# A change to a kernel

A Trainium2 kernel in Tile for eight cores. Each change is traced through the code before it is run; then its result is given, and at the end why.

## The inputs

From the reference program:

~~~python
D_MODEL = 1024
BATCH = 1
SEQ = 1024
DEPTH = 1
GRID_W = 64
CTX_LEN = 256
N_MIXERS = 2
N_MOD = 6
NORM_EPS = 1e-6
NA_HEADS = 16
NA_HEAD_DIM = D_MODEL // NA_HEADS
NA_WIN_H = 8
NA_WIN_W = 16
HY_FILTER_WIDTH = 64
HY_EMB_DIM = 33
HY_BANDS = (HY_EMB_DIM - 1) // 2
HY_SHORT_WIDTH = 3
HY_DECAY_TARGET = 1e-2
HY_SHORT_DECAY_PCT = 0.3
HY_LONG_DECAY_PCT = 1.5
D_FF = 2816
FFN_CONV_WIDTH = 3
kernel_name = 'hybrid_na_hyena_diffusion_block'
~~~

The reference program's inputs, by name, type and shape, before any split over the cores:

~~~text
x: bfloat16 [1, 1024, 1024]
c: bfloat16 [1, 1024]
ctx: bfloat16 [1, 256, 1024]
c_ctx: bfloat16 [1024]
l0_w_mod: bfloat16 [1024, 6144]
l0_b_mod: bfloat16 [6144]
l0_norm1: bfloat16 [1024]
l0_norm2: bfloat16 [1024]
l0_na_w_qkv: bfloat16 [1024, 3072]
l0_na_q_gain: bfloat16 [64]
l0_na_k_gain: bfloat16 [64]
l0_na_rpb: bfloat16 [16, 15, 31]
l0_na_w_o: bfloat16 [1024, 1024]
l0_ffn_w_up: bfloat16 [1024, 5632]
l0_ffn_conv_w: bfloat16 [3, 2816]
l0_ffn_conv_b: bfloat16 [2816]
l0_ffn_w_down: bfloat16 [2816, 1024]
l1_w_mod: bfloat16 [1024, 6144]
l1_b_mod: bfloat16 [6144]
l1_norm1: bfloat16 [1024]
l1_norm2: bfloat16 [1024]
l1_hy_w_in: bfloat16 [1024, 3072]
l1_hy_b_in: bfloat16 [3072]
l1_hy_short_w: bfloat16 [3, 3072]
l1_hy_short_b: bfloat16 [3072]
l1_hy_f_w1: bfloat16 [33, 64]
l1_hy_f_b1: bfloat16 [64]
l1_hy_f_w2: bfloat16 [64, 64]
l1_hy_f_b2: bfloat16 [64]
l1_hy_f_w3: bfloat16 [64, 64]
l1_hy_f_b3: bfloat16 [64]
l1_hy_f_wout: bfloat16 [64, 2048]
l1_hy_f_freq: bfloat16 [64]
l1_hy_d_bias: bfloat16 [1024]
l1_hy_w_out: bfloat16 [1024, 1024]
l1_hy_b_out: bfloat16 [1024]
l1_ffn_w_up: bfloat16 [1024, 5632]
l1_ffn_conv_w: bfloat16 [3, 2816]
l1_ffn_conv_b: bfloat16 [2816]
l1_ffn_w_down: bfloat16 [2816, 1024]
~~~

## The kernel

This version passes the check below. Parts that the changes do not touch are left out, as marked.

~~~python
import numpy as np
import ml_dtypes
from concourse import act_sets, mybir
import concourse.bass as bass
F32 = mybir.dt.float32
BF = mybir.dt.bfloat16
H16 = mybir.dt.float16
ALU = mybir.AluOpType
AF = mybir.ActivationFunctionType
AX = mybir.AxisListType
ET = mybir.EngineType
G8 = [list(range(8))]
CORES = ("core_a", "core_b", "hbm")
D = 1024
KC0 = [0, 8, 24, 40]
NKC = [23, 31, 31, 24]
KR0 = [0, 4]
NKR = [11, 12]
MSK = {0: 0, 1: 1, 2: 1, 3: 2}
NEG = 1.0e30
EPS = 1e-6
def input_shard_spec():
    return {
        "c": (None, CORES),
        "c_ctx": (CORES,),
        "l0_w_mod": (CORES, None),
        "l0_na_rpb": (CORES, None, None),
        "l0_ffn_conv_w": (None, CORES),
        "l0_ffn_conv_b": (CORES,),
    }
def _masks():
    m = np.zeros((128, 6, 12 * 31), np.float32)
    for g in range(2):
# ... lines 34 to 41 stand in the diff
                kc = KC0[j] + np.arange(nc_)
                ok = ((kr >= r0) & (kr < r0 + 8))[:, None] & ((kc >= c0) & (kc < c0 + 16))[None, :]
                m[p, g * 3 + q3, : nk * nc_] = np.where(ok, 0.0, NEG).reshape(-1)
    return m.astype(ml_dtypes.bfloat16)
def kernel(tc, ins, outs):
    nc = tc.nc
    import contextlib
    with contextlib.ExitStack() as es:
        cp = es.enter_context(tc.tile_pool(name="const", bufs=1))
        wp = es.enter_context(tc.tile_pool(name="work", bufs=2))
        pp = es.enter_context(tc.tile_pool(name="psum", bufs=2, space=bass.MemoryType.PSUM))
        def T(shape, dt, name, tag=None):
            return cp.tile(shape, dt, name=name, tag=tag or name)
        es.enter_context(tc.manual_schedule(engines={ET.PE, ET.Activation, ET.DVE, ET.SP}))
        def mm_tile():
            return pp.tile([128, 512], F32, tag="mm", name="mm")
        def tp_tile():
            return pp.tile([128, 1024], H16, tag="tp", name="tp")
        def s_tile():
            return pp.tile([128, 1024], F32, tag="S", name="S")
        DEP = mybir.DependencyInfo(mybir.DependencyClass.Sync, mybir.DependencyReason.DATA)
# ... lines 63 to 122 stand in the diff
                for h in range(2):
# ... lines 124 to 166 stand in the diff
        cvr = T([4, 352], BF, "cvr")
        nc.sync.dma_start(out=cvr[0:3, :], in_=ins["l0_ffn_conv_w"][:, :])
        nc.sync.dma_start(out=cvr[3:4, :], in_=ins["l0_ffn_conv_b"][:].unsqueeze(0))
# ... lines 170 to 200 stand in the diff
        nc.vector.tensor_copy(vecT[:], vps2[:, 0:32])
# ... lines 202 to 207 stand in the diff
        nc.vector.tensor_reduce(m1s[:].rearrange("p k c -> p (k c)"), m1all[:].rearrange("p r f -> p f r"), AX.X, ALU.add)
# ... lines 209 to 333 stand in the diff
        nc.vector.tensor_tensor(qkg[:], gT32[:, 0:1], gT32[:, 1:2], ALU.mult)
# ... lines 335 to 357 stand in the diff
        m2s = T([128, 32], F32, "m2s")
        b2T = T([128, 32], F32, "b2T")
        md = {}
        def mod2():
            mps = mm_tile()
            for ch in range(32):
                nc.tensor.matmul(mps[:, ch:ch + 1], wm2[:, ch * 128:(ch + 1) * 128], sc[:, 0:1], start=True, stop=True)
            md["m2"] = nc.vector.tensor_copy(m2[:], mps[:, 0:32])
            with tc.collective(replica_groups=G8, shared_outs=[m2all[:]], sems=1) as cc:
                (rs,) = cc.sems
                n = cc.remote_dma_broadcast_einops(m2all[:], m2[:], remote_sem=rs, repeat="R p f -> S p R f")
                cc.wait_inc(rs, n, acquire=[m2all[:]])
        def mod2_b():
            tpb = pp.tile([128, 1024], BF, tag="tp", name="tpb")
            nc.tensor.transpose(tpb[:, 0:32], b2[:], identb[0:32, 0:32])
            nc.vector.tensor_copy(b2T[:], tpb[:, 0:32])
            nc.vector.tensor_reduce(m2s[:], m2all[:].rearrange("p r f -> p f r"), AX.X, ALU.add)
            nc.vector.tensor_tensor(m2s[:], m2s[:], b2T[:], ALU.add)
# ... lines 376 to 383 stand in the diff
            for k in range(8):
                nc.tensor.transpose(tpb[:, k * 128:(k + 1) * 128], xo[:, k * 128:(k + 1) * 128], identb[:])
            nc.vector.tensor_copy(xoT[:], tpb[:].rearrange("p (k r) -> p k r", k=8))
        wo = T([128, 8, D], BF, "wo", "wo")
        wup = T([128, 8, 2, 352], BF, "wup")
        wdA = T([128, 3, 3, D], BF, "wdA", "big1")
        wdB = T([128, 3, 3, D], BF, "wdB")
        wdC = T([128, 3, D], BF, "wdC", "wqkv")
        wdD = T([128, 3, D], BF, "wdD", "wdD")
        wdn = [wdB[:, 0], wdB[:, 1], wdB[:, 2], wdD[:], wdA[:, 0], wdA[:, 1], wdA[:, 2], wdC[:]]
        def load_wo():
            for i in range(4):
                after(nc.sync.dma_start(out=wo[:, 2 * i:2 * i + 2, :], in_=ins["l0_na_w_o"].rearrange("(k p) f -> p k f", p=128)[:, 2 * i:2 * i + 2, :]), md["m2"])
        def load_wup():
# ... lines 398 to 404 stand in the diff
        kT3 = kT[:, 0:1024].rearrange("p (r c) -> p r c", c=64)
        oTs = [T([128, 8, 64], H16, f"oTs{g}") for g in range(2)]
        oTr = [T([128, 8, 64], H16, f"oTr{g}") for g in range(2)]
        units = [(g, j, h) for g in range(2) for j in range(4) for h in range(2)]
        st = {}
        def geo(u):
            g, j, h = units[u]
            nr, ncl = NKR[g], NKC[j]
            n = 256 + nr * ncl
            nb0 = min(nr, 256 // ncl)
            off = 256 - nb0 * ncl
            chunks = [(0, 128), (128, 128)]
            for i in range(3):
                chunks.append((256 + 4 * i * ncl, min(4, nr - 4 * i) * ncl))
            return g, j, h, nr, ncl, n, nb0, off, chunks
        def at_s(p):
            Ss = [s_tile(), s_tile()]
            for piece in range(3):
                for hh in range(2):
# ... lines 424 to 430 stand in the diff
                        nc.tensor.matmul(S[:, off + 256:512], lhs, kT3[hp, KR0[g]:KR0[g] + nb0, KC0[j]:KC0[j] + ncl], start=True, stop=True)
                    elif nr > nb0:
                        nc.tensor.matmul(S[:, 512:512 + (nr - nb0) * ncl], lhs, kT3[hp, KR0[g] + nb0:KR0[g] + nr, KC0[j]:KC0[j] + ncl], start=True, stop=True)
            for hh in range(2):
                u = 2 * p + hh
                g, j, h, nr, ncl, n, nb0, off, chunks = geo(u)
                sb = wp.tile([128, 640], F32, tag="sb", name="sb", bufs=2)
                mx = wp.tile([128, 1], F32, tag="mx", name="mx", bufs=4)
                nc.vector.tensor_tensor_reduce(sb[:, 0:n], Ss[hh][:, off:off + n], Bt[g, MSK[j], h][:], 1.0, 3.0e38, ALU.add, ALU.min, mx[:])
                P = Pst[u % 4]
                st["exp", u] = nc.scalar.activation(P[:, 0:n], sb[:, 0:n], AF.Exp, bias=mx[:, 0:1], scale=-1.0)
                st[u] = P
        def at_t(u):
            g, j, h, nr, ncl, n, nb0, off, chunks = geo(u)
            P = st[u]
            tp = tp_tile()
            for ci, (c0, w) in enumerate(chunks):
                nc.tensor.transpose(tp[:, ci * 128:(ci + 1) * 128], P[:, c0:c0 + 128], ident)
            PT = wp.tile([128, 640], H16, tag="PT", name="PT", bufs=4)
            if u % 4 == 3:
                nc.scalar.copy(PT[:], tp[:, 0:640])
            else:
                nc.vector.tensor_copy(PT[:], tp[:, 0:640])
            st[u] = PT
        def at_v(u):
            g, j, h, nr, ncl, n, nb0, off, chunks = geo(u)
            PT = st[u]
            if h == 0:
                st["o", g, j] = mm_tile()
            ops = st["o", g, j]
            o = ops[:, h * 65:(h + 1) * 65]
            for ci, (c0, w) in enumerate(chunks):
                rhs = vctx[:, ci, h, :] if ci < 2 else V2[0:w, KR0[g] // 4 + ci - 2, j, h * 65:(h + 1) * 65]
                nc.tensor.matmul(o, PT[0:w, ci * 128:(ci + 1) * 128], rhs, start=(ci == 0), stop=(ci == 4))
            if h == 1:
                o3 = ops[:, 0:130].rearrange("p (h d) -> p h d", h=2)
                rc = wp.tile([128, 2, 1], F32, tag="rc", name="rc")
                nc.vector.reciprocal(rc[:], o3[:, :, 64:65])
                on = wp.tile([128, 2, 64], H16, tag="on", name="on")
                nc.vector.tensor_tensor(on[:], o3[:, :, 0:64], rc[:].broadcast_to([128, 2, 64]), ALU.mult)
                st["on", g, j] = on
# ... lines 472 to 478 stand in the diff
                (rs,) = cc.sems
                n = cc.remote_dma_broadcast_einops(oTr[g][:], oTs[g][:], remote_sem=rs, rearrange="R P S F -> S P R F")
                cc.wait_inc(rs, n, acquire=[oTr[g][:]])
        x1T = [T([128, 8, 64], F32, f"x1T{g}") for g in range(2)]
        h2 = [T([128, 8, 64], H16, f"h2_{g}") for g in range(2)]
        h2t = T([128, 2, 8, 512], H16, "h2t", "xin")
        h2all = [h2t[:, g] for g in range(2)]
        def oproj_a(g, half):
            if half == 0:
                st["sq", g] = wp.tile([128, 8, 64], BF, tag="w2", name="sq2", bufs=4)
                st["xA", g] = wp.tile([128, 8, 64], F32, tag="w2", name="x1A", bufs=4)
            ps3 = mm_tile()[:, 0:256].rearrange("p (j r) -> p j r", j=4)
            x1 = x1T[g]
            hs = slice(4 * half, 4 * half + 4)
            for j in range(4):
                for s in range(8):
                    jj = 4 * half + j
                    nc.tensor.matmul(ps3[:, j, :], wo[:, s, jj * 128:(jj + 1) * 128], oTr[g][:, s, :], start=(s == 0), stop=(s == 7))
            for j in range(4):
                jj = 4 * half + j
                nc.vector.scalar_tensor_tensor(x1[:, jj, :], ps3[:, j, :], G1[:, jj:jj + 1], xoT[:, jj, g * 64:(g + 1) * 64], ALU.mult, ALU.add)
            nc.scalar.activation(st["sq", g][:, hs, :], x1[:, hs, :], AF.Square)
            nc.gpsimd.tensor_tensor(st["xA", g][:, hs, :], x1[:, hs, :], A2[:, hs].unsqueeze(2).broadcast_to([128, 4, 64]), ALU.mult)
        def oproj_b(g):
            pn = st["pn", g] = mm_tile()
            for j in range(8):
                nc.tensor.matmul(pn[0:64, 0:1], st["sq", g][:, j, :], ones[:], start=(j == 0), stop=(j == 7))
            r2 = st["r2", g] = wp.tile([64, 1], F32, tag="r2", name="r2")
            nc.vector.tensor_scalar(r2[:], pn[0:64, 0:1], 1.0 / D, EPS, ALU.mult, ALU.add)
            nc.gpsimd.tensor_tensor(r2[:], r2[:], mhalf[0:64, 0:1], ALU.pow)
        def oproj_c(g):
            pn = st["pn", g]
            nc.tensor.matmul(pn[:, 64:128], st["r2", g][:, 0:1].broadcast_to([64, 128]), identf[:], start=True, stop=True)
            xr = wp.tile([128, 8, 64], F32, tag="w2", name="xr", bufs=4)
            nc.vector.tensor_tensor(xr[:], st["xA", g][:], pn[:, 64:128].unsqueeze(1).broadcast_to([128, 8, 64]), ALU.mult)
            nc.vector.tensor_tensor(h2[g][:], xr[:], SH2.unsqueeze(2).broadcast_to([128, 8, 64]), ALU.add)
            with tc.collective(replica_groups=G8, shared_outs=[h2all[g]], sems=1) as cc:
                (rs,) = cc.sems
                n = cc.remote_dma_broadcast_einops(h2all[g], h2[g][:].rearrange("p k r -> p (k r)"), remote_sem=rs, repeat="R p f -> S p R f")
                cc.wait_inc(rs, n, acquire=[h2all[g]])
        gT = [T([128, 3, 512], BF, f"gT{g}", ("mk", "gT1")[g]) for g in range(2)]
        gTr = [T([128, 8, 3, 64], BF, f"gTr{g}", f"wm{g + 1}") for g in range(2)]
# ... lines 521 to 528 left out
        def up_mm(g, t, i):
            hv = h2all[g].rearrange("p s (k r) -> p s k r", k=8)
            n = 128 if t < 2 else 96
            if i == 1:
                st["up", t] = s_tile()
            o = st["up", t][0:n, 512 * (1 - i):512 * (2 - i)]
            for k in range(8):
                nc.tensor.matmul(o, wup[:, k, i, t * 128:t * 128 + n], hv[:, :, k, :], start=(k == 0), stop=(k == 7))
        def up_ev(g, t):
            n = 128 if t < 2 else 96
            ps = st["up", t]
            pg, pa = ps[0:n, 0:512], ps[0:n, 512:1024]
            tt = wp.tile([128, 512], F32, tag="w2", name="tt", bufs=4)
            tv = tt[0:n, :]
            first = nc.scalar.activation(tv, pg, AF.Identity, bias=CB[0:n, t:t + 1], scale=CW[0:n, t, 1:2])
            nc.vector.scalar_tensor_tensor(tv[:, 1:512], pg[:, 0:511], CW[0:n, t, 0:1], tv[:, 1:512], ALU.mult, ALU.add)
            nc.vector.scalar_tensor_tensor(tv[:, 0:511], pg[:, 1:512], CW[0:n, t, 2:3], tv[:, 0:511], ALU.mult, ALU.add)
# ... lines 546 to 549 left out
            else:
                nc.vector.scalar_tensor_tensor(tv[:, 0:1], edge[0:n, t, 2:3], CW[0:n, t, 0:1], tv[:, 0:1], ALU.mult, ALU.add)
            ge = wp.tile([128, 512], F32, tag="w2", name="ge", bufs=4)
            nc.scalar.activation(ge[0:n, :], tv, AF.Gelu)
            m = 511 if g == 0 else 512
            nc.vector.tensor_tensor(gT[g][0:n, t, 0:m], pa[:, 0:m], ge[0:n, 0:m], ALU.mult)
            return first
        def up_edge():
            hv = h2all[1].rearrange("p s (k r) -> p s k r", k=8)
            pe = mm_tile()
            for t in range(3):
                n = 128 if t < 2 else 96
                for k in range(8):
                    nc.tensor.matmul(pe[0:n, t:t + 1], wup[:, k, 1, t * 128:t * 128 + n], hv[:, 0, k, 0:1], start=(k == 0), stop=(k == 7))
            nc.vector.tensor_copy(edge[:, 0:2, 3], pe[:, 0:2])
            nc.vector.tensor_copy(edge[0:96, 2, 3:4], pe[0:96, 2:3])
            e = wp.tile([128, 3], F32, tag="e", name="e")
            nc.vector.tensor_tensor(e[:], edge[:, :, 3], CW[:, :, 2], ALU.mult)
            nc.vector.tensor_tensor(e[:], e[:], edge[:, :, 0], ALU.add)
            e2 = wp.tile([128, 3], F32, tag="e2", name="e2")
            nc.scalar.activation(e2[:], e[:], AF.Gelu)
            nc.vector.tensor_tensor(gT[0][:, :, 511], e2[:], edge[:, :, 1], ALU.mult)
        def exchange_g(g):
            with tc.collective(replica_groups=G8, shared_outs=[gTr[g][:]], sems=1) as cc:
                (rs,) = cc.sems
                n = cc.remote_dma_broadcast_einops(gTr[g][:], gT[g][:].rearrange("p t (s f) -> p t s f", s=8), remote_sem=rs,
                                                   rearrange="R P t S F -> S P R t F")
                cc.wait_inc(rs, n, acquire=[gTr[g][:]])
        fin = [T([64, D], BF, f"fin{g}", ("xo", "Tall")[g]) for g in range(2)]
        finr = [T([64, 8, D], BF, f"finr{g}", ("wo", "xin")[g]) for g in range(2)]
        def down(g, parts):
            for j0, nj in parts:
                ps = mm_tile()
                ps3 = ps[:, 0:nj * 64].rearrange("p (j r) -> p j r", j=nj)
# ... lines 584 to 592 left out
                ob = wp.tile([128, nj, 64], BF, tag="w2", name="ob", bufs=4)
                for j in range(nj):
                    jj = j0 + j
                    nc.vector.scalar_tensor_tensor(ob[:, j, :], ps3[:, j, :], G2[:, jj:jj + 1], x1T[g][:, jj, :], ALU.mult, ALU.add)
# ... lines 597 to 599 left out
        def finish():
            if not pend:
                return
            g, j0, nj, ob = pend.pop()
            w = nj * 128
            tp = pp.tile([64, 1024], BF, tag="tp", name="tpo")
            for j in range(nj):
                nc.tensor.transpose(tp[:, j * 128:(j + 1) * 128], ob[:, j, :], identb[:])
            c0 = j0 * 128
            fs = fin[g][:, c0:c0 + w]
            nc.vector.tensor_copy(fs, tp[:, 0:w])
            ff = finr[g][:].rearrange("p s d -> p (s d)")[:, finpos[g]:finpos[g] + 8 * w]
            finpos[g] += 8 * w
            fr = ff.rearrange("p (s d) -> p s d", s=8)
            with tc.collective(replica_groups=G8, shared_outs=[fr], sems=1) as cc:
                (rs,) = cc.sems
                n = cc.remote_dma_broadcast_einops(fr, fs, remote_sem=rs, repeat="R p f -> S p R f")
                cc.wait_inc(rs, n, acquire=[fr])
            nc.sync.dma_start(out=outs[0][0, g * 512:(g + 1) * 512, c0:c0 + w].rearrange("(s p) d -> p s d", p=64), in_=fr)
        NP = len(units) // 2
        def attn_step(i):
            if i < NP:
                at_s(i)
            if 0 <= i - 1 < NP:
                at_t(2 * i - 2)
                at_t(2 * i - 1)
            if 0 <= i - 2 < NP:
                at_v(2 * i - 4)
                at_v(2 * i - 3)
            if 0 <= i - 3 < NP:
# ... lines 630 to 660 stand in the diff
                oproj_a(0, 0)
            if i == 8:
                oproj_a(0, 1)
            if i == 9:
                oproj_b(0)
                oproj_c(0)
        exchange_o(1)
        wps = s_tile()
        for i in range(16):
            nc.tensor.matmul(wps[:, 0:256], ident, idf[:], start=True, stop=True)
        nc.scalar.activation(warm[:], warm[:], AF.Gelu)
        oproj_a(1, 0)
        oproj_a(1, 1)
        up_mm(0, 0, 1)
        up_mm(0, 0, 0)
        oproj_b(1)
        f0 = up_ev(0, 0)
        up_mm(0, 1, 1)
        oproj_c(1)
        up_mm(0, 1, 0)
        for s in range(3, 6):
            load_wdn(s, f0)
        up_ev(0, 1)
        up(0, 2)
        up_edge()
        exchange_g(0)
# ... lines 687 to 695 left out
~~~

## The check

Each version is built for the chip and then run in the instruction-level simulator with its race detector on. The run must end, and the outputs must be finite and agree with the reference within bounds. A version can fail by a data race, a semaphore race, a deadlock, NaN or inf, wrong values, a read of memory that it has not written, or a refusal by the build. The simulator fills memory that was never written with NaN and refuses most reads of bytes that still belong to an earlier tile. Tile gives a tile its slot at its first write; tiles of one tag take their slots in the order in which the code first writes them, while other ready work may be reordered; a deadlock over slots is found when the kernel is built.

## Change 1, to the kernel above

~~~diff
--- before.py
+++ after.py
@@ -34,8 +34,8 @@
         for q3, j in ((0, 0), (1, 1), (2, 3)):
             nk, nc_ = NKR[g], NKC[j]
             for p in range(128):
-                qr = 8 * g + 7 - p // 16
-                qc = 16 * j + 15 - p % 16
+                qr = 8 * g + p // 16
+                qc = 16 * j + p % 16
                 r0 = min(max(qr - 4, 0), 8)
                 c0 = min(max(qc - 8, 0), 48)
                 kr = KR0[g] + np.arange(nk)
@@ -63,60 +63,69 @@
         def after(inst, other):
             tc.add_manual_dep(inst.ins, other.ins.name, DEP, reason="prefetch order")
         craw = T([128, 2], BF, "craw")
-        nc.sync.dma_start(out=craw[:, 0:1], in_=ins["c"][0].unsqueeze(1))
+        nc.scalar.dma_start(out=craw[:, 0:1], in_=ins["c"][0].unsqueeze(1))
         nc.scalar.dma_start(out=craw[:, 1:2], in_=ins["c_ctx"][:].unsqueeze(1))
+        wm1 = T([128, 2048], BF, "wm1", "wm1")
+        nc.scalar.dma_start(out=wm1[:], in_=ins["l0_w_mod"][:, 0:2048])
+        pid = nc.sync.partition_id()
+        xo = T([128, D], BF, "xo")
+        for hf in range(2):
+            nc.sync.dma_start(out=xo[hf * 64:(hf + 1) * 64, :], in_=ins["x"][0, bass.ds(pid * 64 + hf * 512, 64), :])
+        idf_d = nc.inline_tensor(np.concatenate([np.eye(128), np.eye(128)[::-1]], axis=1).astype(np.float16), name="ident_h")
+        idf = T([128, 256], H16, "idf")
+        nc.sync.dma_start(out=idf[:], in_=idf_d[:])
+        ident, flip = idf[:, 0:128], idf[:, 128:256]
+        xc = T([32, D], BF, "xc")
+        nc.sync.dma_start(out=xc[:], in_=ins["ctx"][0, bass.ds(pid * 32, 32), :])
+        wqkv = T([128, 8, 384], BF, "wqkv", "wqkv")
+        wq_src = ins["l0_na_w_qkv"].rearrange("(k p) f -> p k f", p=128)
+        def load_w(i):
+            return nc.sync.dma_start(out=wqkv[:, :, i * 128:(i + 1) * 128], in_=wq_src[:, :, bass.ds(pid * 128 + i * 1024, 128)])
+        load_w(1)
         identb_d = nc.inline_tensor(np.eye(128).astype(ml_dtypes.bfloat16), name="ident_b")
         identb = T([128, 128], BF, "identb")
-        nc.scalar.dma_start(out=identb[:], in_=identb_d[:])
-        wm1 = T([128, 2048], BF, "wm1", "wm1")
-        nc.sync.dma_start(out=wm1[:], in_=ins["l0_w_mod"][:, 0:2048])
+        nc.sync.dma_start(out=identb[:], in_=identb_d[:])
         vec = T([32, 128], BF, "vec")
         nc.sync.dma_start(out=vec[0:16, :], in_=ins["l0_b_mod"][0:2048].rearrange("(a b) -> a b", b=128))
         nc.sync.dma_start(out=vec[16:24, :], in_=ins["l0_norm1"][:].rearrange("(a b) -> a b", b=128))
         nc.sync.dma_start(out=vec[24:32, :], in_=ins["l0_norm2"][:].rearrange("(a b) -> a b", b=128))
-        xin = T([128, 10, D], BF, "xin", "xin")
-        xsrc = ins["x"][0].rearrange("(t p) d -> p t d", p=128)
-        def load_x(t):
-            return nc.sync.dma_start(out=xin[:, t:t + 2, :], in_=xsrc[:, t:t + 2, :])
-        load_x(0)
-        idf_d = nc.inline_tensor(np.concatenate([np.eye(128), np.eye(128)[::-1]], axis=1).astype(np.float16), name="ident_h")
-        idf = T([128, 256], H16, "idf")
-        nc.sync.dma_start(out=idf[:], in_=idf_d[:])
-        ident, flip = idf[:, 0:128], idf[:, 128:256]
         zt = T([1, 1240], BF, "zt")
         nc.gpsimd.memset(zt[:], 0.0)
         NPAD = 155
         tab = nc.dram_tensor("rpb_tab", [1, 1240], BF)
         nc.sync.dma_start(out=zt[0:1, NPAD:NPAD + 930], in_=ins["l0_na_rpb"].rearrange("h a b -> (h a b)").unsqueeze(0))
-        pid = nc.sync.partition_id()
-        wqkv = T([128, 8, 384], BF, "wqkv", "wqkv")
-        wq_src = ins["l0_na_w_qkv"].rearrange("(k p) f -> p k f", p=128)
-        def load_w(i):
-            return nc.sync.dma_start(out=wqkv[:, :, i * 128:(i + 1) * 128], in_=wq_src[:, :, bass.ds(pid * 128 + i * 1024, 128)])
         wz = T([128, 512], BF, "wz", "wdD")
         nc.gpsimd.memset(wz[:], 0.0)
         wps = s_tile()
         def fill(n):
             for i in range(n):
                 nc.tensor.matmul(wps[:, 0:512], wz[:, 0:128], wz[:], start=True, stop=True)
-        fill(5)
-        Pst = [T([128, 640], H16, f"P{i}") for i in range(4)]
-        for i in range(4):
-            nc.gpsimd.memset(Pst[i][:], 0.0)
+        fill(3)
         warm = T([128, 1], F32, "warm")
         nc.vector.memset(warm[:], 1.0)
         nc.scalar.add_instruction(mybir.InstLoadActFuncSet(name=nc.get_next_instruction_name(), act_func_set_id=[a.name for a in act_sets.SETS].index("natural_log_exp_and_others"), engine=ET.Activation, ins=[], outs=[]))
         nc.scalar.activation(warm[:], warm[:], AF.Ln)
         ones = T([128, 1], BF, "ones")
         nc.vector.memset(ones[:], 1.0)
+        blk = T([128, 128], BF, "blk")
+        nc.vector.memset(blk[:], 0.0)
+        for h in range(2):
+            nc.vector.memset(blk[64 * h:64 * h + 64, 64 * h:64 * h + 64], 1.0)
         mhalf = T([128, 1], F32, "mhalf")
         nc.vector.memset(mhalf[:], -0.5)
         epsc = T([128, 1], F32, "epsc")
         nc.vector.memset(epsc[:], EPS)
-        vsb = T([128, 8, 2, 65], H16, "vsb")
-        nc.vector.memset(vsb[:, :, :, 64:65], 1.0)
+        gT32 = T([128, 14], F32, "gT32")
+        nc.vector.memset(gT32[:], 0.0)
         vctx = T([128, 2, 2, 65], H16, "vctx")
         nc.vector.memset(vctx[:, :, :, 64:65], 1.0)
+        V2 = T([128, 4, 4, 130], H16, "V2")
+        nc.gpsimd.memset(V2[:], 1.0)
+        VW = T([128, 2, 4, 256], H16, "VW")
+        nc.gpsimd.memset(VW[:], 0.0)
+        Pst = [T([128, 640], H16, f"P{i}") for i in range(4)]
+        for i in range(4):
+            nc.gpsimd.memset(Pst[i][:], 0.0)
         Bt = {}
         for g in range(2):
             for q3, j in ((0, 0), (1, 1), (2, 3)):
@@ -124,43 +133,63 @@
                     Bt[g, q3, h] = T([128, 256 + NKR[g] * NKC[j]], BF, f"B{g}{q3}{h}")
                     nc.gpsimd.memset(Bt[g, q3, h][:, 0:256], 0.0)
         def rsqrt(out, in_, n):
-            nc.scalar.activation(out, in_, AF.Ln, bias=epsc[:, 0:1], scale=1.0 / n)
+            nc.scalar.activation(out, in_, AF.Ln, bias=epsc[0:out.shape[0], 0:1], scale=1.0 / n)
             nc.scalar.activation(out, out, AF.Exp, scale=-0.5)
+        ss = T([128, 2], F32, "ss")
+        rstd = T([128, 2], F32, "rstd")
         ce = T([128, 2], F32, "ce")
         nc.scalar.activation(ce[:], craw[:], AF.Exp, scale=-1.0)
         nc.vector.tensor_scalar(ce[:], ce[:], 1.0, None, ALU.add)
         nc.vector.reciprocal(ce[:], ce[:])
         sc = T([128, 2], H16, "sc")
         nc.vector.tensor_tensor(sc[:], craw[:], ce[:], ALU.mult)
+        junk = wp.tile([128, D], BF, tag="w2", name="junk", bufs=4)
+        nc.scalar.activation(junk[:], xo[:], AF.Square, accum_out=ss[:, 0:1])
+        rsqrt(rstd[:, 0:1], ss[:, 0:1], D)
+        xh = wp.tile([128, D], H16, tag="w2", name="xh", bufs=4)
+        nc.vector.tensor_scalar(xh[:], xo[:], rstd[:, 0:1], None, ALU.mult)
+        tp = tp_tile()
+        for k in range(8):
+            nc.tensor.transpose(tp[:, k * 128:(k + 1) * 128], xh[:, k * 128:(k + 1) * 128], ident)
         mps = mm_tile()
         for ch in range(16):
             nc.tensor.matmul(mps[:, ch * 2:ch * 2 + 2], wm1[:, ch * 128:(ch + 1) * 128], sc[:], start=True, stop=True)
-        fill(3)
+        hown = [T([128, 8, 64], H16, f"hown{i}") for i in range(2)] + [T([128, 8, 32], H16, "hown2")]
+        hbig = T([128, 20 * 512], H16, "hbig", "big1")
+        hall = [hbig[:, 0:4096].rearrange("p (s f) -> p s f", s=8), hbig[:, 4096:8192].rearrange("p (s f) -> p s f", s=8),
+                hbig[:, 8192:10240].rearrange("p (s f) -> p s f", s=8)]
+        def gather_h(i):
+            with tc.collective(replica_groups=G8, shared_outs=[hall[i]], sems=1) as cc:
+                (rs,) = cc.sems
+                n = cc.remote_dma_broadcast_einops(hall[i], hown[i][:].rearrange("p k r -> p (k r)"), remote_sem=rs, repeat="R p f -> S p R f")
+                cc.wait_inc(rs, n, acquire=[hall[i]])
         m1 = T([128, 32], F32, "m1")
+        tpv = tp[:].rearrange("p (k r) -> p k r", k=8)
+        nc.vector.tensor_copy(hown[0][:], tpv[:, :, 0:64])
+        gather_h(0)
         m1done = nc.vector.tensor_copy(m1[:], mps[:, 0:32])
         m1all = T([128, 8, 32], F32, "m1all", "mall")
         with tc.collective(replica_groups=G8, shared_outs=[m1all[:]], sems=1) as cc:
             (rs,) = cc.sems
             n = cc.remote_dma_broadcast_einops(m1all[:], m1[:], remote_sem=rs, repeat="R p f -> S p R f")
             cc.wait_inc(rs, n, acquire=[m1all[:]])
-        after(load_w(2), m1done)
-        for t in (2, 4, 6):
-            load_x(t)
+        nc.vector.tensor_copy(hown[1][:], tpv[:, :, 64:128])
+        gather_h(1)
+        fill(6)
         nc.sync.dma_start(out=tab[:, :], in_=zt[:])
-        load_w(0)
-        load_w(1)
-        TL = 520
+        TL = 480
         Tall = T([128, 2, TL], BF, "Tall")
         for h in range(2):
             nc.sync.dma_start(
                 out=Tall[:, h, :],
                 in_=bass.AP(tensor=tab, offset=NPAD + h * 465 - 132, ap=[[31, 8], [1, 16], [1, TL]]),
             )
+        after(load_w(2), m1done)
+        load_w(0)
         gk = T([2, 128], BF, "gk")
         for i, nm in enumerate(("l0_na_q_gain", "l0_na_k_gain")):
             nc.sync.dma_start(out=gk[i:i + 1, :].rearrange("o (h d) -> o h d", h=2),
                               in_=ins[nm][:].unsqueeze(0).unsqueeze(0).broadcast_to([1, 2, 64]))
-        nc.sync.dma_start(out=xin[:, 8:10, :], in_=ins["ctx"][0].rearrange("(t p) d -> p t d", p=128))
         mk_d = nc.inline_tensor(_masks(), name="na_masks")
         mk = T([128, 6, 372], BF, "mk")
         nc.sync.dma_start(out=mk[:], in_=mk_d[:])
@@ -170,31 +199,13 @@
         identf_d = nc.inline_tensor(np.eye(64).astype(np.float32), name="ident_f")
         identf = T([64, 64], F32, "identf")
         nc.sync.dma_start(out=identf[:], in_=identf_d[:])
-        wm2 = T([128, 4096], BF, "wm2", "wm2")
-        b2 = T([32, 128], BF, "b2")
-        xo = T([128, D], BF, "xo")
-        for i in range(2):
-            nc.sync.dma_start(out=wm2[:, 2048 * i:2048 * i + 2048], in_=ins["l0_w_mod"][:, 2048 + 2048 * i:4096 + 2048 * i])
-        nc.sync.dma_start(out=b2[:], in_=ins["l0_b_mod"][2048:6144].rearrange("(a b) -> a b", b=128))
-        for hf in range(2):
-            nc.sync.dma_start(out=xo[hf * 64:(hf + 1) * 64, :], in_=ins["x"][0, bass.ds(pid * 64 + hf * 512, 64), :])
-        xT = T([128, 8, 1280], BF, "xT", "big1")
-        ss = T([128, 10], F32, "ss")
-        rstd = T([128, 10], F32, "rstd")
-        def x_tile(t):
-            tp = pp.tile([128, 1024], BF, tag="tp", name="tpx")
-            for k in range(8):
-                nc.tensor.transpose(tp[:, k * 128:(k + 1) * 128], xin[:, t, k * 128:(k + 1) * 128], identb[:])
-            nc.vector.tensor_copy(xT[:, :, t * 128:(t + 1) * 128], tp[:].rearrange("p (k r) -> p k r", k=8))
-        def x_stat(t):
-            junk = wp.tile([128, D], BF, tag="w2", name="junk", bufs=4)
-            nc.scalar.activation(junk[:], xin[:, t, :], AF.Square, accum_out=ss[:, t:t + 1])
-        def x_rstd(t0, t1):
-            rsqrt(rstd[:, t0:t1], ss[:, t0:t1], D)
-        for t in range(4):
-            x_stat(t)
-        x_rstd(0, 4)
-        x_tile(0)
+        nc.scalar.activation(junk[0:32, :], xc[:], AF.Square, accum_out=ss[0:32, 1:2])
+        rsqrt(rstd[0:32, 1:2], ss[0:32, 1:2], D)
+        xch = wp.tile([32, D], H16, tag="w2", name="xch", bufs=4)
+        nc.vector.tensor_scalar(xch[:], xc[:], rstd[0:32, 1:2], None, ALU.mult)
+        tpc = tp_tile()
+        for k in range(8):
+            nc.tensor.transpose(tpc[:, k * 32:(k + 1) * 32], xch[:, k * 128:(k + 1) * 128], ident[0:32, 0:32])
         vps2 = pp.tile([128, 64], BF, tag="mm", name="vps2")
         nc.tensor.transpose(vps2[:, 0:32], vec[:], identb[0:32, 0:32])
         vecT = T([128, 32], F32, "vecT")
@@ -202,6 +213,7 @@
         N1, N2 = vecT[:, 16:24], vecT[:, 24:32]
         b1p = T([128, 8], F32, "b1p")
         nc.vector.tensor_scalar(b1p[:], vecT[:, 8:16], 1.0, None, ALU.add)
+        fill(6)
         A1 = T([128, 8, 2], F32, "A1")
         SH1 = T([128, 8, 2], H16, "SH1")
         m1s = T([128, 16, 2], F32, "m1s")
@@ -209,125 +221,104 @@
         nc.vector.tensor_tensor(A1[:], m1s[:, 8:16, :], b1p[:].unsqueeze(2).broadcast_to([128, 8, 2]), ALU.add)
         nc.vector.tensor_tensor(A1[:], A1[:], N1.unsqueeze(2).broadcast_to([128, 8, 2]), ALU.mult)
         nc.vector.tensor_tensor(SH1[:], m1s[:, 0:8, :], vecT[:, 0:8].unsqueeze(2).broadcast_to([128, 8, 2]), ALU.add)
-        x_tile(1)
-        fill(3)
         wx = T([128, 8, 384], H16, "wx")
-        wc = T([128, 8, 256], H16, "wc")
-        for k in range(8):
-            nc.vector.tensor_scalar(wx[:, k, 256:384], wqkv[:, k, 256:384], A1[:, k, 0:1], None, ALU.mult)
-        brow = [T([128, 384], F32, "brow0"), T([128, 256], F32, "brow1")]
-        bcol = T([128, 6], H16, "bcol")
+        def scale_w(c, nact):
+            cs = slice(c * 128, c * 128 + 128)
+            for k in range(8):
+                if k >= 8 - nact:
+                    nc.scalar.activation(wx[:, k, cs], wqkv[:, k, cs], AF.Identity, scale=A1[:, k, 0:1])
+                else:
+                    nc.vector.tensor_scalar(wx[:, k, cs], wqkv[:, k, cs], A1[:, k, 0:1], None, ALU.mult)
+        bcol = T([128, 4], F32, "bcol")
         def bias_cols(chunks):
             ps = mm_tile()
-            for i in chunks:
+            for c in chunks:
                 for k in range(8):
-                    nc.tensor.matmul(ps[:, 2 * i:2 * i + 2], wqkv[:, k, i * 128:(i + 1) * 128], SH1[:, k, :], start=(k == 0), stop=(k == 7))
-            lo, hi = 2 * chunks[0], 2 * chunks[-1] + 2
-            nc.vector.tensor_copy(bcol[:, lo:hi], ps[:, lo:hi])
-        def bias_row(c, chunks):
-            ps = mm_tile()
-            for i in chunks:
-                nc.tensor.matmul(ps[:, i * 128:(i + 1) * 128], bcol[:, 2 * i + c:2 * i + c + 1].broadcast_to([128, 128]), ident, start=True, stop=True)
-            lo, hi = 128 * chunks[0], 128 * chunks[-1] + 128
-            d = 128 * c
-            nc.vector.tensor_copy(brow[c][:, lo - d:hi - d], ps[:, lo:hi])
-        x_tile(2)
-        fill(2)
-        bias_cols([2])
-        bias_row(0, [2])
-        x_tile(3)
-        def scale_qk(w, t, c, lo):
-            dst, src, sc1 = w[:, t, 0:256], wqkv[:, t, lo:lo + 256], A1[:, t, c:c + 1]
-            if t < 4:
-                nc.vector.tensor_scalar(dst, src, sc1, None, ALU.mult)
-            elif t < 6:
-                nc.scalar.activation(dst, src, AF.Identity, scale=sc1)
-            else:
-                nc.gpsimd.tensor_scalar(dst, src, sc1, None, ALU.mult)
-        def v_tile(t):
-            ps = mm_tile()
-            for k in range(8):
-                nc.tensor.matmul(ps[:, 0:128], xT[:, k, t * 128:(t + 1) * 128], wx[:, k, 256:384], start=(k == 0), stop=(k == 7))
-            nc.vector.scalar_tensor_tensor(vsb[:, t, :, 0:64], ps[:, 0:128].rearrange("p (h d) -> p h d", h=2), rstd[:, t:t + 1],
-                                           brow[0][:, 256:384].rearrange("p (h d) -> p h d", h=2), ALU.mult, ALU.add)
-        for t in range(4, 8):
-            x_stat(t)
-        x_rstd(4, 8)
-        v_tile(0)
-        v_tile(1)
-        for t in range(2, 6):
-            x_tile(t + 2)
-            v_tile(t)
-        v_tile(6)
-        v_tile(7)
-        for t in range(8):
-            scale_qk(wx, t, 0, 0)
-        bias_cols([0, 1])
-        bias_row(0, [0, 1])
-        V2 = T([128, 4, 4, 130], H16, "V2")
-        vs4 = vsb[:].rearrange("p (i e) h d -> p i e (h d)", e=2)
-        for j in range(4):
-            for u in range(2):
-                for e in range(2):
-                    d0 = (e * 2 + u) * NKC[j]
-                    nc.sync.dma_start(out=V2[d0:d0 + NKC[j], :, j, :],
-                                      in_=vs4[u * 64 + KC0[j]:u * 64 + KC0[j] + NKC[j], :, e, :])
+                    nc.tensor.matmul(ps[:, c:c + 1], wqkv[:, k, c * 128:(c + 1) * 128], SH1[:, k, 0:1], start=(k == 0), stop=(k == 7))
+            nc.vector.tensor_copy(bcol[:, chunks[0]:chunks[-1] + 1], ps[:, chunks[0]:chunks[-1] + 1])
+        scale_w(1, 3)
+        hc = wp.tile([128, 8, 32], F32, tag="hc", name="hc", bufs=1)
+        nc.vector.tensor_tensor(hc[:], tpc[:, 0:256].rearrange("p (k r) -> p k r", k=8), A1[:, :, 1:2].broadcast_to([128, 8, 32]), ALU.mult)
+        hcdone = nc.vector.tensor_tensor(hown[2][:], hc[:], SH1[:, :, 1:2].broadcast_to([128, 8, 32]), ALU.add)
+        gather_h(2)
+        bias_cols([1, 2])
+        scale_w(2, 3)
+        scale_w(0, 0)
         qT = T([128, 2, 4, 8, 16], H16, "qT")
         kT = T([128, 1280], H16, "kT")
-        ssq = T([128, 10, 4], F32, "ssq")
-        rq = T([128, 10, 4], F32, "rq")
-        last_qk = {}
-        qps = {}
-        pst, sqs, qks, tpt = {}, {}, {}, {}
-        def nsub(t):
-            return 2 if t >= 8 else 4
-        def qk_mm(t):
-            ps = pst[t] = mm_tile()
-            w = wc if t >= 8 else wx
+        qkd = {}
+        ps_of, sum_of = {}, {}
+        def proj(nm, i):
+            c = "qkv".index(nm)
+            n = 512 if i < 2 else 256
+            if nm == "v":
+                ps = mm_tile()[:, 0:n]
+            else:
+                S = s_tile()
+                ps = S[:, 0:n]
+                sum_of[nm, i] = S[:, 512:512 + n]
+            ps_of[nm, i] = ps
+            hv = hall[i].rearrange("p s (k r) -> p s k r", k=8)
+            w = wx if i < 2 else wqkv
             for k in range(8):
-                nc.tensor.matmul(ps[:, 0:256], xT[:, k, t * 128:(t + 1) * 128], w[:, k, 0:256], start=(k == 0), stop=(k == 7))
-        def qk_a(t):
-            ps = pst[t]
-            ctx = t >= 8
-            ncol = nsub(t) * 64
-            qp = wp.tile([128, 256], F32, tag="qp", name="qp", bufs=4)
-            qps[t] = qp
-            nc.vector.scalar_tensor_tensor(qp[:, 0:ncol], ps[:, 0:ncol], rstd[:, t:t + 1], brow[1 if ctx else 0][:, 0:ncol], ALU.mult, ALU.add)
-            if ctx:
-                nc.vector.scalar_tensor_tensor(vctx[:, t - 8, :, 0:64], ps[:, 128:256].rearrange("p (h d) -> p h d", h=2), rstd[:, t:t + 1],
-                                               brow[1][:, 128:256].rearrange("p (h d) -> p h d", h=2), ALU.mult, ALU.add)
-            sq = sqs[t] = wp.tile([128, 256], F32, tag="sq", name="sq", bufs=2)
-            nc.scalar.activation(sq[:, 0:ncol], qp[:, 0:ncol], AF.Square)
-        def qk_b(t):
-            ns = nsub(t)
-            nc.vector.tensor_reduce(ssq[:, t, 0:ns], sqs[t][:, 0:ns * 64].rearrange("p (s d) -> p s d", d=64), AX.X, ALU.add)
-            rsqrt(rq[:, t, 0:ns], ssq[:, t, 0:ns], 64)
-        def qk_c(t):
-            ns = nsub(t)
-            ncol = ns * 64
-            qk = qks[t] = wp.tile([128, 256], H16, tag="qk", name="qk")
-            nc.vector.tensor_tensor(qk[:, 0:ncol].rearrange("p (s d) -> p s d", d=64), qps[t][:, 0:ncol].rearrange("p (s d) -> p s d", d=64),
-                                    rq[:, t, 0:ns].unsqueeze(2).broadcast_to([128, ns, 64]), ALU.mult)
-        def qk_d(t):
-            qk = qks[t]
+                nc.tensor.matmul(ps, w[:, k, c * 128:(c + 1) * 128], hv[:, :, k, :], start=(k == 0), stop=(k == 7))
+        def qk_sq(nm, i):
+            c = "qkv".index(nm)
+            ps = ps_of[nm, i]
+            n = ps.shape[1]
+            sq = wp.tile([128, 512], BF, tag="sq", name="sq", bufs=2)
+            if i < 2:
+                nc.scalar.activation(sq[:, 0:n], ps, AF.Square, bias=bcol[:, c:c + 1])
+            else:
+                nc.scalar.activation(sq[:, 0:n], ps, AF.Square)
+            qkd["sq", nm, i] = sq
+        def qk_sum(nm, i):
+            n = 512 if i < 2 else 256
+            nc.tensor.matmul(sum_of[nm, i], blk[:], qkd["sq", nm, i][:, 0:n], start=True, stop=True)
+        def qk_fin(nm, i):
+            c = "qkv".index(nm)
+            ps = ps_of[nm, i]
+            n = ps.shape[1]
+            rs = wp.tile([128, 512], F32, tag="w2", name="rs", bufs=4)
+            rsqrt(rs[:, 0:n], sum_of[nm, i], 64)
+            if nm == "q":
+                nc.vector.tensor_scalar(rs[:], rs[:], qkg[:, 0:1], None, ALU.mult)
+                for j in range(2):
+                    qkd["q", i] = nc.vector.scalar_tensor_tensor(qT[:, i, :, 4 * j:4 * j + 4, :].rearrange("p j u v -> p u j v"),
+                                                   ps[:, 256 * j:256 * j + 256].rearrange("p (u j v) -> p u j v", u=4, j=4), bcol[:, c:c + 1],
+                                                   rs[:, 256 * j:256 * j + 256].rearrange("p (u j v) -> p u j v", u=4, j=4), ALU.add, ALU.mult)
+            elif i < 2:
+                qkd["k", i] = nc.vector.scalar_tensor_tensor(kT[:, i * 512:i * 512 + 512], ps, bcol[:, c:c + 1], rs[:], ALU.add, ALU.mult)
+            else:
+                qkd["k", i] = nc.vector.tensor_tensor(kT[:, 1024:1280], ps, rs[:, 0:256], ALU.mult)
+        def v_ev(i):
+            vt = qkd["v", i] = wp.tile([128, 512], H16, tag="vt", name="vt", bufs=2)
+            if i < 2:
+                nc.scalar.activation(vt[:], ps_of["v", i], AF.Identity, bias=bcol[:, 2:3])
+                v3 = vt[:].rearrange("p (r c) -> p r c", c=64)
+                for j in range(4):
+                    nc.vector.tensor_copy(VW[:, i, j, 0:8 * NKC[j]].rearrange("p (r c) -> p r c", r=8), v3[:, :, KC0[j]:KC0[j] + NKC[j]])
+            else:
+                nc.scalar.copy(vt[:, 0:256], ps_of["v", i])
+        def v_tp(i):
             tp = tp_tile()
-            if t < 8:
-                nc.tensor.transpose(tp[:, 0:128], qk[:, 0:128], flip)
-                nc.tensor.transpose(tp[:, 128:256], qk[:, 128:256], ident)
-                u0 = 6 - (2 * t) % 8
-                nc.scalar.activation(qT[:, t // 4, :, u0:u0 + 2, :].rearrange("p j u v -> p u j v"),
-                                     tp[:, 0:128].rearrange("p (u j v) -> p u j v", u=2, j=4), AF.Identity, scale=qkg[:, 0:1])
-                last_qk[t] = nc.scalar.copy(kT[:, t * 128:(t + 1) * 128], tp[:, 128:256])
+            if i < 2:
+                for ii in range(2):
+                    for j in range(4):
+                        b = (ii * 4 + j) * 128
+                        nc.tensor.transpose(tp[:, b:b + 128], VW[:, i, j, 4 * ii * NKC[j]:4 * ii * NKC[j] + 128], ident)
+                for ii in range(2):
+                    nc.vector.tensor_copy(V2[:, 2 * i + ii].rearrange("p j (h d) -> p j h d", h=2)[:, :, :, 0:64],
+                                          tp[:, ii * 512:ii * 512 + 512].rearrange("p (j h d) -> p j h d", j=4, h=2))
             else:
-                nc.tensor.transpose(tp[:, 0:128], qk[:, 0:128], ident)
-                last_qk[t] = nc.scalar.copy(kT[:, t * 128:(t + 1) * 128], tp[:, 0:128])
+                for ci in range(2):
+                    nc.tensor.transpose(tp[:, ci * 128:ci * 128 + 128], qkd["v", i][:, ci * 128:ci * 128 + 128], ident)
+                nc.vector.tensor_copy(vctx[:, :, :, 0:64], tp[:, 0:256].rearrange("p (c h d) -> p c h d", c=2, h=2))
         gp = pp.tile([128, 64], BF, tag="mm", name="gp")
         nc.tensor.transpose(gp[:, 0:2], gk[:], identb[0:2, 0:2])
         for i in range(3):
             n = 128 if i < 2 else 96
             nc.tensor.transpose(gp[0:n, 2 + 4 * i:6 + 4 * i], cvr[:, i * 128:i * 128 + n], identb[0:4, 0:4])
-        gT32 = T([128, 14], F32, "gT32")
-        nc.vector.memset(gT32[:], 0.0)
         nc.vector.tensor_copy(gT32[:, 0:10], gp[:, 0:10])
         nc.vector.tensor_copy(gT32[0:96, 10:14], gp[0:96, 10:14])
         qkg = T([128, 1], F32, "qkg")
@@ -335,23 +326,48 @@
         nc.vector.tensor_scalar(qkg[:], qkg[:], -0.125, None, ALU.mult)
         CW = gT32[:, 2:14].rearrange("p (t w) -> p t w", w=4)
         CB = CW[:, :, 3]
+        Tn = T([128, 2, TL], BF, "Tn")
+        tS = s_tile()
+        for h in range(2):
+            nc.tensor.matmul(tS[:, h * 512:h * 512 + TL], flip, Tall[:, h, :], start=True, stop=True)
+        nc.scalar.copy(Tn[:], tS[:].rearrange("p (h f) -> p h f", h=2)[:, :, 0:TL])
         for (g, q3, h), b in Bt.items():
             j = (0, 1, 3)[q3]
             n = NKR[g] * NKC[j]
             off = 132 + (KR0[g] - 8 * g) * 31 + (KC0[j] - 16 * j)
-            src = Tall[:, h, off:off + NKR[g] * 31].rearrange("p (a b) -> p a b", b=31)[:, :, 0:NKC[j]]
+            src = Tn[:, h, off:off + NKR[g] * 31].rearrange("p (a b) -> p a b", b=31)[:, :, 0:NKC[j]]
             nc.gpsimd.tensor_tensor(b[:, 256:256 + n].rearrange("p (a b) -> p a b", b=NKC[j]),
                                     mk[:, g * 3 + q3, 0:n].rearrange("p (a b) -> p a b", b=NKC[j]), src, ALU.subtract)
-        def prep_ctx(i):
-            if i in (0, 1):
-                x_tile(8 + i)
-            if i in (1, 2):
-                x_stat(7 + i)
-                for t in range(4 * i - 4, 4 * i):
-                    scale_qk(wc, t, 1, 128)
-            if i == 3:
-                x_rstd(8, 10)
-                bias_row(1, [1, 2])
+        fill(4)
+        proj("k", 0)
+        qk_sq("k", 0)
+        bias_cols([0])
+        proj("v", 0)
+        qk_sum("k", 0)
+        qk_fin("k", 0)
+        proj("q", 0)
+        v_ev(0)
+        qk_sq("q", 0)
+        proj("k", 1)
+        qk_sum("q", 0)
+        qk_sq("k", 1)
+        v_tp(0)
+        proj("v", 1)
+        qk_fin("q", 0)
+        qk_sum("k", 1)
+        proj("k", 2)
+        qk_fin("k", 1)
+        qk_sq("k", 2)
+        proj("v", 2)
+        qk_sum("k", 2)
+        qk_fin("k", 2)
+        v_ev(1)
+        v_ev(2)
+        wm2 = T([128, 4096], BF, "wm2", "wm2")
+        b2 = T([32, 128], BF, "b2")
+        for i in range(2):
+            after(nc.sync.dma_start(out=wm2[:, 2048 * i:2048 * i + 2048], in_=ins["l0_w_mod"][:, 2048 + 2048 * i:4096 + 2048 * i]), qkd["k", 0])
+        nc.sync.dma_start(out=b2[:], in_=ins["l0_b_mod"][2048:6144].rearrange("(a b) -> a b", b=128))
         A2 = T([128, 8], F32, "A2")
         m2all = T([128, 8, 32], F32, "m2all", "mall")
         m2 = T([128, 32], F32, "m2")
@@ -376,8 +392,6 @@
             nc.vector.tensor_scalar(A2[:], m2s[:, 16:24], 1.0, None, ALU.add)
             nc.vector.tensor_tensor(A2[:], A2[:], N2, ALU.mult)
         G1, SH2, G2 = m2s[:, 0:8], m2s[:, 8:16], m2s[:, 24:32]
-        order = (0, 1, 2, 3, 4, 5, 8, 9, 6, 7)
-        no = len(order)
         xoT = T([128, 8, 128], BF, "xoT")
         def xo_t():
             tpb = pp.tile([128, 1024], BF, tag="tp", name="tpb")
@@ -398,7 +412,7 @@
             wu_src = ins["l0_ffn_w_up"].rearrange("(k p) f -> p k f", p=128)
             for i in range(2):
                 for kk in range(0, 8, 4):
-                    after(nc.sync.dma_start(out=wup[:, kk:kk + 4, i, :], in_=wu_src[:, kk:kk + 4, bass.ds(pid * 352 + i * 2816, 352)]), last_qk[9])
+                    after(nc.sync.dma_start(out=wup[:, kk:kk + 4, i, :], in_=wu_src[:, kk:kk + 4, bass.ds(pid * 352 + i * 2816, 352)]), qkd["k", 1])
         def load_wdn(s, dep):
             after(nc.sync.dma_start(out=wdn[s][:, 0:2, :], in_=ins["l0_ffn_w_down"][s * 352:s * 352 + 256, :].rearrange("(t p) f -> p t f", p=128)), dep)
             after(nc.sync.dma_start(out=wdn[s][0:96, 2, :], in_=ins["l0_ffn_w_down"][s * 352 + 256:s * 352 + 352, :]), dep)
@@ -424,7 +438,7 @@
                     g, j, h, nr, ncl, n, nb0, off, chunks = geo(2 * p + hh)
                     S = Ss[hh]
                     hp = slice(64 * h, 64 * h + 64)
-                    lhs = qT[hp, g, 3 - j, :, :].rearrange("p u v -> p (u v)")
+                    lhs = qT[hp, g, j, :, :].rearrange("p u v -> p (u v)")
                     if piece == 0:
                         nc.tensor.matmul(S[:, off:off + 256], lhs, kT[hp, 1024:1280], start=True, stop=True)
                     elif piece == 1:
@@ -472,7 +486,7 @@
         def at_n(u):
             g, j, h = units[u]
             tp = tp_tile()
-            nc.tensor.transpose(tp[:, 0:128], st["on", g, j][:].rearrange("p h d -> p (h d)"), flip)
+            nc.tensor.transpose(tp[:, 0:128], st["on", g, j][:].rearrange("p h d -> p (h d)"), ident)
             nc.scalar.copy(oTs[g][:, :, 16 * j:16 * j + 16], tp[:, 0:128].rearrange("p (r c) -> p r c", c=16))
         def exchange_o(g):
             with tc.collective(replica_groups=G8, shared_outs=[oTr[g][:]], sems=1) as cc:
@@ -630,31 +644,24 @@
                 at_n(2 * i - 5)
             if i in (1, 2, 3):
                 load_wdn(i - 1, st["exp", 2 * i])
-        for i in range(no + 4):
-            if 0 <= i - 3 < no:
-                qk_c(order[i - 3])
-            if i < no:
-                qk_mm(order[i])
-            if 0 <= i - 3 < no:
-                qk_d(order[i - 3])
-            if i < no:
-                qk_a(order[i])
-            if 0 <= i - 1 < no:
-                qk_b(order[i - 1])
-            prep_ctx(i)
-            if i == 5:
+        for i in range(NP + 3):
+            attn_step(i)
+            if i == 0:
+                proj("q", 1)
+                qk_sq("q", 1)
+                v_tp(1)
+                v_tp(2)
+                load_wup()
+            if i == 1:
+                qk_sum("q", 1)
+                qk_fin("q", 1)
+            if i == 2:
                 mod2()
-            if i == 8:
+                load_wo()
+            if i == 3:
                 xo_t()
-            if i == 9:
-                load_wo()
-            if i >= 12:
-                attn_step(i - 12)
-            if i == 12:
-                load_wup()
-        mod2_b()
-        for i in range(2, NP + 3):
-            attn_step(i)
+            if i == 4:
+                mod2_b()
             if i == 6:
                 exchange_o(0)
             if i == 7:
~~~

### Trace

1. Hunks in order.
 - `_masks`: `qr`, `qc` become ascending.
 - Setup: `craw`, `wm1` move to the ACT queue. `xo`, `xc` load only a core's own rows. `blk`, `V2`, `VW`, `Pst` are memset; `xin`, `vsb` go.
 - `rsqrt` slices `epsc`. `hown`, `hbig` (tag `big1`) and `gather_h` are new. `TL` goes from 520 to 480.
 - The ctx norm uses `xch` and `tpc`. `scale_w`, `bias_cols`, `proj`, `qk_sq`, `qk_sum`, `qk_fin`, `v_ev`, `v_tp` replace the token-major path, using PSUM tags `S`, `mm`, `tp`.
 - `Tn` is built by a `flip` matmul; the `Bt` sources move to it.
 - `load_wup` depends on `qkd["k", 1]`; `at_s` uses `j`, not `3 - j`; `at_n` uses `ident`.
 - The main loop runs `attn_step(i)` first and places the second `q` projection inside it.

2. Bias table. Is the shorter `Tall` long enough? `off` is largest for g=0, j=0: 132, plus 11*31=341, gives 473 <= 480. For g=1 it is 132-124=8, plus 12*31=372, gives 380. The DRAM read starts at 155+h*465-132, at most 488, and ends at 488+7*31+15+479=1199, inside 1240. `flip` maps partition p to 127-p, so `qr`, `qc` reversed in `Tall` become ascending in `Tn`, matching `_masks`, `at_s` and `ident` in `at_n`. That suspicion closes.

3. Gather layout. Is `hall` in token order? Core s sends `hown[i]` as `(k r)`, where `xo` half i holds rows s*64+i*512 onward. In `proj`, `hv[:, :, k, :]` has order s then r, 8*64=512 columns, so column = token within half i. For i=2 it is 8*32=256. `hown[2]` has A1 and SH1 column 1 applied already, so plain `wqkv` without `bcol` is the right weight. Halves 0 and 1 use `wx` and `bcol`. Closed.

4. Values. `VW[:, i, j, 0:8*NKC[j]]` fills up to 248 of 256 columns, the rest being zero by memset. `v_tp` reads from 4*ii*NKC[j]: at 31 columns, 124 to 252, in range. The result goes to `V2[:, 2*i+ii]`, and `at_v` indexes `KR0[g]//4 + ci - 2`, so four-row blocks agree. Column 64 of each head keeps the 1.0 of the `V2` memset, since only `0:64` is overwritten. `qT` for half i and `kT` are written as (u, j, v) and token order. No unwritten read appears here.

5. Pool tags other than `S`. Tag `mm` (2 slots): `mps`, `vps2`, bias, `gp`, bias, v0, v1, v2. The v2 write needs v0, which `v_ev(0)` frees earlier in the code. Tag `sq` (2): the k1 tile needs k0's, read by `qk_sum("k", 0)`, earlier. Tag `vt` (2): the third needs the first, read by the `VW` copies, earlier. `wdA` waits for `hbig`, last read by `proj("q", 1)`, before `load_wdn(4, f0)`. These close.

6. Tag `S`: `s_tile` is [128, 1024] fp32, 4 KiB or two banks, with the pool's `bufs=2`. S takes 4 banks, `mm` 2, `tp` 2: all 8 that the Trainium skill's PSUM page gives. So exactly two S slots exist. Walk the first writes:
 - `wps` and `tS` hold both. `fill(4)` is the last use of `wps`; the Tn copy ends `tS`.
 - `proj("k", 0)` and `proj("q", 0)` take these.
 - `proj("k", 1)` needs k0's slot, freed by `qk_fin("k", 0)`, earlier in the code.
 - `proj("k", 2)` needs q0's slot, freed by `qk_fin("q", 0)`, earlier.
 - `attn_step(0)`: `at_s(0)` takes k1's and k2's slots, both finished earlier.
 - i=0: `proj("q", 1)` takes the slot of one at_s(0) tile, freed by its `tensor_tensor_reduce`, earlier.

7. Now i=1. Does `at_s(1)` find two free slots? The loop calls `attn_step(i)` before `if i == 1: qk_sum("q", 1); qk_fin("q", 1)`. `at_s(1)` does `Ss = [s_tile(), s_tile()]`. Piece 0, hh=0 writes its first tile into the other at_s(0) slot. Piece 0, hh=1 writes `S[:, off:off + 256]` of the second tile. The two slots are then held by q1 and by the first tile of at_s(1).

8. Can the first tile of at_s(1) free up? Its reader, `tensor_tensor_reduce(sb, Ss[hh]...)`, needs pieces 1 and 2, which stand after piece 0, hh=1 on PE. So it cannot.

9. Can q1 free up? `sum_of["q", 1]` is `S[:, 512:1024]` of the same tile. It is written by `qk_sum("q", 1)`, a PE matmul, then read by `rsqrt` in `qk_fin`, and `ps_of["q", 1]` is read by DVE there. All stand after `attn_step(1)`. The tile's release therefore waits on a PE matmul later in the code than the at_s(1) matmul that waits for the release.

10. Could `qk_sum("q", 1)` be moved ahead? It is not a first write, and its inputs `blk` and `sq` are ready once `qk_sq("q", 1)` at i=0 has run, so a free scheduler could hoist it. The kernel however opens `tc.manual_schedule(engines={ET.PE, ET.Activation, ET.DVE, ET.SP})`, which by its name keeps PE in written order. With PE fixed, the cycle is: at_s(1) second tile, slot of q1, `qk_sum("q", 1)`, at_s(1) second tile. The meaning of that call rests on its name, so some doubt stays.

11. Other neighbours. The i=2 and later steps use only at_s's S pairs, each freed by its own reduction before the next pair. `mod2` takes one `mm` tile, copied at once. These would not stop the kernel.

12. Weighing. Values, layouts and the other tags hold. The one fault is the S ring: three tiles live around i=1 with two slots, the oldest one finishing only after the newest is first written. Under in-order PE it is certain on every schedule and would be found as a slot deadlock at build. The forecast is a deadlock, with the remaining chance resting on a scheduler that hoists `qk_sum("q", 1)`.

Verdict before the run: it deadlocks (chance of passing: 27 in 100).

### Result

The version was refused by the build.

~~~text
AssertionError: scalar_tensor_tensor: out lowers to [[1024, 128], [16, 4], [128, 4], [1, 16]], which has 3 free dimensions of more than one element; the compiler back end takes at most two besides the partition dimension (contiguous dimensions merge: slice or rearrange the operand so that they do, or issue one scalar_tensor_tensor per outer index) (the compiler back end: "ScalarTensorTensor instruction requires 2D or 3D inputs")
~~~

## Trying a fix

The message refuses a `scalar_tensor_tensor` whose output has three free dimensions, where two are allowed. Its output pattern is the `qT` write in `qk_fin`: 1024 is the row of `qT`, 2*4*8*16, over 128 partitions. `rearrange("p j u v -> p u j v")` then gives four `u` at step 16, four blocks at step 128 and 16 contiguous `v`, none of which merge. The change set this off; the old write was an `activation`. A repair has to fix one index per instruction. Fixing the column block makes the output 128 contiguous elements and each input 8 by 16, in four instructions. The printed `kT` writes have one free dimension. The build stopped before slots were judged, so the `S` cycle of steps 7 to 10 is mended too: `qk_sum("q", 1)` and `qk_fin("q", 1)` must precede `at_s(1)`.

~~~diff
--- before.py
+++ after.py
@@ -284,8 +284,8 @@
             if nm == "q":
                 nc.vector.tensor_scalar(rs[:], rs[:], qkg[:, 0:1], None, ALU.mult)
-                for j in range(2):
-                    qkd["q", i] = nc.vector.scalar_tensor_tensor(qT[:, i, :, 4 * j:4 * j + 4, :].rearrange("p j u v -> p u j v"),
-                                                   ps[:, 256 * j:256 * j + 256].rearrange("p (u j v) -> p u j v", u=4, j=4), bcol[:, c:c + 1],
-                                                   rs[:, 256 * j:256 * j + 256].rearrange("p (u j v) -> p u j v", u=4, j=4), ALU.add, ALU.mult)
+                for j in range(4):
+                    qkd["q", i] = nc.vector.scalar_tensor_tensor(qT[:, i, j, :, :],
+                                                   ps.rearrange("p (u j v) -> p u j v", u=8, j=4)[:, :, j, :], bcol[:, c:c + 1],
+                                                   rs[:].rearrange("p (u j v) -> p u j v", u=8, j=4)[:, :, j, :], ALU.add, ALU.mult)
             elif i < 2:
                 qkd["k", i] = nc.vector.scalar_tensor_tensor(kT[:, i * 512:i * 512 + 512], ps, bcol[:, c:c + 1], rs[:], ALU.add, ALU.mult)
@@ -653,5 +653,4 @@
                 v_tp(2)
                 load_wup()
-            if i == 1:
                 qk_sum("q", 1)
                 qk_fin("q", 1)
~~~

Each output becomes one contiguous run and each input two free dimensions, so the refusal should go. The four blocks cover the same 512 columns. With the q1 sum and finish at i=0, both `S` slots are free before the second tile of `at_s(1)` is written, and no tile is added. The remaining risk is another refusal or a race in the new gathers that the first message hid; the walked tags and layouts make a pass more likely. Chance of passing: 76 in 100.

The patched version passed the check.

The run confirms a build and a simulator pass for both hunks together; it was not run on a chip. The first hunk cures the operand fault and keeps the direct `qT` write; the second, untested alone, gives up placing q1's sum and finish behind `attn_step(1)`. A flat product with a separate permuted write, through `nc.scalar.activation` as before, is another place to mend, so "A repair has to fix one index per instruction" is stricter than the message. The forecast's "both `S` slots are free before the second tile of `at_s(1)` is written" holds only for the point before `at_s(1)` starts: at the write of its second tile, the first tile holds one slot.

## Why change 1 failed

The deciding rule comes from the message: `scalar_tensor_tensor` takes at most two free dimensions of more than one element, after contiguous ones merge. `for j in range(2)` halved `u` and left every dimension in place. Before the change the permuted write went through `nc.scalar.activation`, which the passing kernel's build accepted.

The slot rule behind the second hunk is that a tile's release must not need an instruction that stands, on an in-order engine, behind a write that waits for its slot. The refused build reported no such cycle, and no version with only the first hunk was run.

On a chip. The build refuses this version, so no program exists and nothing reaches a chip.

The trace in hindsight. Step 4 missed the fault. It said "`qT` for half i and `kT` are written as (u, j, v) and token order" and checked only where values land, assuming the DVE instruction could take that operand. No step counted dimensions per instruction. The earlier kernel wrote the same kind of permuted view through `nc.scalar.activation`, so moving it to `scalar_tensor_tensor` was the change to test; the limit itself is printed only in the message.

Steps 7 to 10 argued for an S-slot cycle, which would be a second fault. The patched version does not have that order, so its pass neither confirms nor refutes the cycle, and step 10's in-order PE rests on a name. Step 12 was false where it said "The one fault is the S ring": the build refused an operand shape that no step had examined, and it reported no deadlock.

Step 5 is incomplete: it skips tags `w2` and `tp`.

To carry over. When a permuted view moves to `scalar_tensor_tensor`, lower each operand to step and count pairs, merge what is contiguous, and check that at most two free dimensions remain; slicing a dimension removes it only when one element is left.
